# Final row chunk of the second layer's FFN finished in two column halves: last down-projection matmuls, post-norm statistics, residual update and output store

A Trainium2 kernel in raw Bass, reviewed for correctness before it was run.

## The reference

~~~python
import jax, jax.numpy as jnp
from jax import lax
import numpy as np
D_MODEL = 1024
BATCH = 1
SEQ = 512
DEPTH = 2
N_MIXERS = 2
SSD_EXPAND = 2
D_INNER = SSD_EXPAND * D_MODEL
HEAD_DIM = 64
N_SSD_HEADS = D_INNER // HEAD_DIM
N_SSD_GROUPS = 4
HEADS_PER_GROUP = N_SSD_HEADS // N_SSD_GROUPS
D_STATE = 128
SSD_CONV = 4
CHUNK = 128
D_XBC = D_INNER + 2 * N_SSD_GROUPS * D_STATE
D_IN_PROJ = D_INNER + D_XBC + N_SSD_HEADS
DT_MIN = 1e-3
DT_MAX = 1e-1
A_MIN = 1.0
A_MAX = 16.0
POOL_WINDOWS = (2, 4, 8, 16)
N_POOL_GROUPS = len(POOL_WINDOWS)
POOL_GROUP_DIM = D_MODEL // N_POOL_GROUPS
D_FF = 2816
FFN_CONV = 3
EPS = 1e-6
kernel_name = 'hybrid_ssd_pool_convffn_trunk'
def rms_norm(x, w):
    xf = x.astype(jnp.float32)
    xf = xf * lax.rsqrt(jnp.mean(xf * xf, axis=-1, keepdims=True) + EPS)
    return (xf * w.astype(jnp.float32)).astype(x.dtype)
def causal_depthwise_conv(x, w, b):
    k = w.shape[0]
    y = lax.conv_general_dilated(x, w[:, None, :].astype(x.dtype), window_strides=(1,),
                                 padding=[(k - 1, 0)],
                                 dimension_numbers=('NWC', 'WIO', 'NWC'),
                                 feature_group_count=x.shape[-1])
    return y + b.astype(x.dtype)
def segsum_decay(a_cum):
    q = a_cum.shape[-1]
    mask = jnp.tril(jnp.ones((q, q), dtype=bool))
    diff = a_cum[..., :, None] - a_cum[..., None, :]
    return jnp.exp(jnp.where(mask, diff, -jnp.inf))
def ssd_chunked(xh, dt, a, bm, cm):
    b, l, h, p = xh.shape
    g, n = bm.shape[2], bm.shape[3]
    r = h // g
    nc = l // CHUNK
    xf = xh.astype(jnp.float32).reshape(b, nc, CHUNK, g, r, p)
    dtc = dt.reshape(b, nc, CHUNK, g, r)
    bc = bm.astype(jnp.float32).reshape(b, nc, CHUNK, g, n)
    cc = cm.astype(jnp.float32).reshape(b, nc, CHUNK, g, n)
    a_dt = jnp.moveaxis(dtc * a.reshape(g, r), 2, -1)
    a_cum = jnp.cumsum(a_dt, axis=-1)
    xdt = xf * dtc[..., None]
    decay = segsum_decay(a_cum)
    cb = jnp.einsum('bclgn,bcsgn->bcgls', cc, bc)
    y_diag = jnp.einsum('bcgls,bcgrls,bcsgrp->bclgrp', cb, decay, xdt)
    decay_to_end = jnp.exp(a_cum[..., -1:] - a_cum)
    states = jnp.einsum('bcsgn,bcgrs,bcsgrp->bcgrpn', bc, decay_to_end, xdt)
    chunk_decay = jnp.exp(a_cum[..., -1])
    def step(carry, inp):
        st, dec = inp
        return carry * dec[..., None, None] + st, carry
    h0 = jnp.zeros((b, g, r, p, n), jnp.float32)
    _, prev = lax.scan(step, h0, (jnp.moveaxis(states, 1, 0), jnp.moveaxis(chunk_decay, 1, 0)))
    prev = jnp.moveaxis(prev, 0, 1)
    y_off = jnp.einsum('bclgn,bcgrpn,bcgrl->bclgrp', cc, prev, jnp.exp(a_cum))
    return (y_diag + y_off).reshape(b, l, h, p)
def ssd_mixer(u, w_in, conv_w, conv_b, dt_bias, a_log, d_skip, norm_w, w_out):
    b, l, _ = u.shape
    zxbcdt = u @ w_in.astype(u.dtype)
    z, xbc, dt = jnp.split(zxbcdt, [D_INNER, D_INNER + D_XBC], axis=-1)
    xbc = jax.nn.silu(causal_depthwise_conv(xbc, conv_w, conv_b))
    xs, bm, cm = jnp.split(xbc, [D_INNER, D_INNER + N_SSD_GROUPS * D_STATE], axis=-1)
    xh = xs.reshape(b, l, N_SSD_HEADS, HEAD_DIM)
    bm = bm.reshape(b, l, N_SSD_GROUPS, D_STATE)
    cm = cm.reshape(b, l, N_SSD_GROUPS, D_STATE)
    dt = jax.nn.softplus(dt.astype(jnp.float32) + dt_bias.astype(jnp.float32))
    a = -jnp.exp(a_log.astype(jnp.float32))
    y = ssd_chunked(xh, dt, a, bm, cm)
    y = y + d_skip.astype(jnp.float32)[:, None] * xh.astype(jnp.float32)
    y = y.reshape(b, l, D_INNER) * jax.nn.silu(z.astype(jnp.float32))
    yg = y.reshape(b, l, N_SSD_GROUPS, D_INNER // N_SSD_GROUPS)
    yg = yg * lax.rsqrt(jnp.mean(yg * yg, axis=-1, keepdims=True) + EPS)
    y = (yg.reshape(b, l, D_INNER) * norm_w.astype(jnp.float32)).astype(u.dtype)
    return y @ w_out.astype(u.dtype)
def pool_mixer(u, w_pool, scale):
    b, l, d = u.shape
    uf = u.astype(jnp.float32)
    cs = jnp.pad(jnp.cumsum(uf, axis=1), ((0, 0), (1, 0), (0, 0)))
    pos = jnp.arange(1, l + 1, dtype=jnp.float32)[None, :, None]
    groups = []
    for k, w in enumerate(POOL_WINDOWS):
        cg = cs[..., k * POOL_GROUP_DIM:(k + 1) * POOL_GROUP_DIM]
        lagged = jnp.pad(cg, ((0, 0), (w - 1, 0), (0, 0)))[:, :l]
        mean = (cg[:, 1:] - lagged) / jnp.minimum(pos, float(w))
        groups.append(mean - uf[..., k * POOL_GROUP_DIM:(k + 1) * POOL_GROUP_DIM])
    mixed = jnp.stack(groups, axis=2)
    out = jnp.einsum('blgc,gcd->blgd', mixed, w_pool.astype(jnp.float32)).reshape(b, l, d)
    return (out * scale.astype(jnp.float32)).astype(u.dtype)
def conv_ffn(u, w_up, conv_w, conv_b, w_down):
    h = u @ w_up.astype(u.dtype)
    h = causal_depthwise_conv(h, conv_w, conv_b)
    gate, val = jnp.split(h, 2, axis=-1)
    return (jax.nn.silu(gate) * val) @ w_down.astype(u.dtype)
def setup_inputs(seed: int = 0) -> dict:
    key = jax.random.key(seed)
    ks = jax.random.split(key, 24)
    n_ssd = (DEPTH + N_MIXERS - 1) // N_MIXERS
    n_pool = DEPTH // N_MIXERS
    nrm = jax.random.normal
    x = nrm(ks[0], (BATCH, SEQ, D_MODEL), jnp.float32)
    ssd_w_in = nrm(ks[1], (n_ssd, D_MODEL, D_IN_PROJ), jnp.float32) * D_MODEL ** -0.5
    ssd_conv_w = nrm(ks[2], (n_ssd, SSD_CONV, D_XBC), jnp.float32) * SSD_CONV ** -0.5
    ssd_conv_b = nrm(ks[3], (n_ssd, D_XBC), jnp.float32) * 0.01
    u = jax.random.uniform(ks[4], (n_ssd, N_SSD_HEADS), jnp.float32)
    dt0 = jnp.exp(u * (np.log(DT_MAX) - np.log(DT_MIN)) + np.log(DT_MIN))
    ssd_dt_bias = dt0 + jnp.log(-jnp.expm1(-dt0))
    ssd_a_log = jnp.log(jax.random.uniform(ks[5], (n_ssd, N_SSD_HEADS), jnp.float32, A_MIN, A_MAX))
    ssd_d = 1.0 + 0.1 * nrm(ks[6], (n_ssd, N_SSD_HEADS), jnp.float32)
    ssd_norm_w = 1.0 + 0.1 * nrm(ks[7], (n_ssd, D_INNER), jnp.float32)
    ssd_w_out = nrm(ks[8], (n_ssd, D_INNER, D_MODEL), jnp.float32) * D_INNER ** -0.5
    pool_w = nrm(ks[9], (n_pool, N_POOL_GROUPS, POOL_GROUP_DIM, POOL_GROUP_DIM), jnp.float32) * POOL_GROUP_DIM ** -0.5
    pool_scale = 1.0 + 0.1 * nrm(ks[10], (n_pool, D_MODEL), jnp.float32)
    ffn_w_up = nrm(ks[11], (DEPTH, D_MODEL, 2 * D_FF), jnp.float32) * D_MODEL ** -0.5
    ffn_conv_w = nrm(ks[12], (DEPTH, FFN_CONV, 2 * D_FF), jnp.float32) * FFN_CONV ** -0.5
    ffn_conv_b = nrm(ks[13], (DEPTH, 2 * D_FF), jnp.float32) * 0.01
    ffn_w_down = nrm(ks[14], (DEPTH, D_FF, D_MODEL), jnp.float32) * D_FF ** -0.5
    norm_mix_pre = 1.0 + 0.1 * nrm(ks[15], (DEPTH, D_MODEL), jnp.float32)
    norm_mix_post = 1.0 + 0.1 * nrm(ks[16], (DEPTH, D_MODEL), jnp.float32)
    norm_ffn_pre = 1.0 + 0.1 * nrm(ks[17], (DEPTH, D_MODEL), jnp.float32)
    norm_ffn_post = 1.0 + 0.1 * nrm(ks[18], (DEPTH, D_MODEL), jnp.float32)
    return {'x': x, 'ssd_w_in': ssd_w_in, 'ssd_conv_w': ssd_conv_w, 'ssd_conv_b': ssd_conv_b,
            'ssd_dt_bias': ssd_dt_bias, 'ssd_a_log': ssd_a_log, 'ssd_d': ssd_d,
            'ssd_norm_w': ssd_norm_w, 'ssd_w_out': ssd_w_out, 'pool_w': pool_w,
            'pool_scale': pool_scale, 'ffn_w_up': ffn_w_up, 'ffn_conv_w': ffn_conv_w,
            'ffn_conv_b': ffn_conv_b, 'ffn_w_down': ffn_w_down, 'norm_mix_pre': norm_mix_pre,
            'norm_mix_post': norm_mix_post, 'norm_ffn_pre': norm_ffn_pre,
            'norm_ffn_post': norm_ffn_post}
def reference(x, ssd_w_in, ssd_conv_w, ssd_conv_b, ssd_dt_bias, ssd_a_log, ssd_d,
              ssd_norm_w, ssd_w_out, pool_w, pool_scale, ffn_w_up, ffn_conv_w, ffn_conv_b,
              ffn_w_down, norm_mix_pre, norm_mix_post, norm_ffn_pre, norm_ffn_post):
    for i in range(DEPTH):
        j = i // N_MIXERS
        h = rms_norm(x, norm_mix_pre[i])
        if i % N_MIXERS == 0:
            mix = ssd_mixer(h, ssd_w_in[j], ssd_conv_w[j], ssd_conv_b[j], ssd_dt_bias[j],
                            ssd_a_log[j], ssd_d[j], ssd_norm_w[j], ssd_w_out[j])
        else:
            mix = pool_mixer(h, pool_w[j], pool_scale[j])
        x = x + rms_norm(mix, norm_mix_post[i])
        f = conv_ffn(rms_norm(x, norm_ffn_pre[i]), ffn_w_up[i], ffn_conv_w[i], ffn_conv_b[i],
                     ffn_w_down[i])
        x = x + rms_norm(f, norm_ffn_post[i])
    return x
_drawn_inputs = setup_inputs
def setup_inputs(seed=0):
    import zlib
    import numpy as np
    out = dict(_drawn_inputs(seed))
    spreads = {}
    factors = {'ssd_conv_b': 4.5, 'ffn_conv_b': 5.133}
    for name, (base, spread) in spreads.items():
        noise = np.random.default_rng([zlib.crc32(name.encode()), seed]).standard_normal(out[name].shape)
        drawn = base * np.exp(spread * noise) if base else spread * noise
        out[name] = __import__('jax').numpy.asarray(drawn.astype(out[name].dtype))
    for name, factor in factors.items():
        out[name] = (out[name] * factor).astype(out[name].dtype)
    return out
~~~

## The kernel before

This version passed the check below.

Parts that the change does not touch are left out, as marked.

~~~python
from contextlib import ExitStack
import concourse.bass as bass
from concourse import mybir
F32 = mybir.dt.float32
F32R = mybir.dt.float32r
ALU = mybir.AluOpType
ACT = mybir.ActivationFunctionType
P = 128
EPS = 1e-6
POOL_WINDOWS = (2, 4, 8, 16)
EDGE = 16
def hybrid_trunk(nc, x, ssd_w_in, ssd_conv_w, ssd_conv_b, ssd_dt_bias, ssd_a_log, ssd_d, ssd_norm_w,
                 ssd_w_out, pool_w, pool_scale, ffn_w_up, ffn_conv_w, ffn_conv_b, ffn_w_down,
                 norm_mix_pre, norm_mix_post, norm_ffn_pre, norm_ffn_post, out):
    T, D = x.shape[1:]
    DB = D // P
    NCH = T // P
    HALF = T // 2
    D_INNER = ssd_w_out.shape[1]
    IB = D_INNER // P
    HEADS = ssd_a_log.shape[1]
    G = 4
    HPG = HEADS // G
    HD = D_INNER // HEADS
    D_XBC = ssd_conv_w.shape[2]
    CB = D_XBC // P
    SSD_TAPS = ssd_conv_w.shape[1]
    D_FF = ffn_w_down.shape[1]
    FB = D_FF // P
    FFN_TAPS = ffn_conv_w.shape[1]
    QPG = IB // G
    OFF = [(0, 1), (0, 2), (0, 3), (1, 2), (1, 3), (2, 3)]
    assert (T, DB, NCH, IB, HPG, HD, CB, FB) == (512, 8, 4, 16, 8, 64, 24, 22)
    SLAB = 2 * D
    BC_SLABS = (CB - IB) // 2
    X_SLABS = IB // 2
    Z_SLABS = IB // 2
    OUT_SLABS = IB // 2
    UP_SLABS = FB
    DOWN_SLABS = FB // 2
    S_BC = 0
    S_X = S_BC + BC_SLABS
    S_Z = S_X + 1
    S_OUT = S_X + X_SLABS + Z_SLABS
    S_UP = [S_OUT + OUT_SLABS, 0]
    S_DOWN = [S_UP[0] + UP_SLABS, 0]
    S_POOL = S_DOWN[0] + DOWN_SLABS
# ... lines 48 to 57 left out
    ROWS = {}
# ... lines 59 to 63 left out
    PAR_ROWS = at
    PAR_TILES = (PAR_ROWS + P - 1) // P
# ... lines 66 to 79 left out
    with ExitStack() as ctx:
        def sb(name, shape, dt=F32, scope=ctx):
            return scope.enter_context(nc.sbuf_tensor(name, shape, dt))
        def sem(name):
            return ctx.enter_context(nc.semaphore(name))
        bank = ctx.enter_context(nc.psum_tensor("bank", [P, 8, T], F32))
# ... lines 86 to 105 left out
        KB = 256
# ... lines 107 to 110 left out
        with ExitStack() as scope:
# ... lines 112 to 120 left out
            SM = [P, NCH, HEADS]
# ... lines 122 to 150 left out
            wdt_raw = sb("wdt_raw", [P, DB, HEADS], scope=scope)
            wdt_hi = sb("wdt_hi", [P, DB, HEADS], F32R, scope=scope)
            wdt_lo = sb("wdt_lo", [P, DB, HEADS], F32R, scope=scope)
        ac_dram = nc.dram_tensor("ac_dram", (HEADS, T), F32, kind="Internal").ap()
        slab_in = [sem("slab_in0"), sem("slab_in1")]
        hi_ready, lo_ready = sem("hi_ready"), sem("lo_ready")
        pool_scaled = sem("pool_scaled")
        blk_done, dt_mm, z_done = sem("blk_done"), sem("dt_mm"), sem("z_done")
        rows_used, f_done = sem("rows_used"), sem("f_done")
        consts, consts_step, win_ready = sem("consts"), sem("consts_step"), sem("win_ready")
        params_in, heads_loaded = sem("params_in"), sem("heads_loaded")
        par_T, par_ready = sem("par_T"), sem("par_ready")
        x_in = [sem(f"x_in{c}") for c in range(NCH)]
        pre_in, post_in, second_in = sem("pre_in"), sem("post_in"), sem("second_in")
        f_sq, f_rms, f_rr, t_ready, x_new = sem("f_sq"), sem("f_rms"), sem("f_rr"), sem("t_ready"), sem("x_new")
        x_sq, x_rms, x_rr, xn_ready = sem("x_sq"), sem("x_rms"), sem("x_rr"), sem("xn_ready")
        tr_done, h_hi_ready, h_ready = sem("tr_done"), sem("h_hi_ready"), sem("h_ready")
        out_stored = sem("out_stored")
        wdt_in, wdt_hi_ready, wdt_ready = sem("wdt_in"), sem("wdt_hi_ready"), sem("wdt_ready")
        dt_feat_ready, dt_T = sem("dt_feat_ready"), sem("dt_T")
        dt_vec, dt_act, cum_ready, end_ready = sem("dt_vec"), sem("dt_act"), sem("cum_ready"), sem("end_ready")
        ac_rows_mm, ac_rows_ready, ac_stored = sem("ac_rows_mm"), sem("ac_rows_ready"), sem("ac_stored")
        rows_in, fs_in = [sem("rows_in0"), sem("rows_in1")], [sem("fs_in0"), sem("fs_in1")]
        conv_tap, conv_part, conv_done, conv_silu = sem("conv_tap"), sem("conv_part"), sem("conv_done"), sem("conv_silu")
        cb_mm, diag_ready, off_ready = sem("cb_mm"), sem("diag_ready"), sem("off_ready")
        x_tok_mm, xdt_ready, xde_ready = sem("x_tok_mm"), sem("xdt_ready"), sem("xde_ready")
        diff_ready, relu_ready, exp_ready, m_ready = sem("diff_ready"), sem("relu_ready"), sem("exp_ready"), sem("m_ready")
        fs_ready, yo_mm, yd_mm, gate_ready = sem("fs_ready"), sem("yo_mm"), sem("yd_mm"), sem("gate_ready")
        y_step, y_done = sem("y_step"), sem("y_done")
        ysq_ready, ysq_added, sum_mm = sem("ysq_ready"), sem("ysq_added"), sem("sum_mm")
        grms_ready, grr_ready, spread_mm, gs_ready = sem("grms_ready"), sem("grr_ready"), sem("spread_mm"), sem("gs_ready")
        yn_ready, y_hi_ready, y_ready = sem("yn_ready"), sem("y_hi_ready"), sem("y_ready")
        gate_silu, u_ready, act_hi_ready, act_ready = sem("gate_silu"), sem("u_ready"), sem("act_hi_ready"), sem("act_ready")
        PRIMED = {
            "vector": [u_ready, act_ready],
        }
        def prime(eng, name):
# ... lines 188 to 192 left out
        def by_cols(tile):
            return tile[:].rearrange("p (k n) -> p k n", n=2 * P)
        def by_rows(tile):
            return tile[:].rearrange("p (k n) -> p k n", n=D)
        def by_group(tile):
            return tile[:].rearrange("p (g k n) -> p g k n", g=G, k=2)
        def chunked(ap, n=P):
            return ap.rearrange("p (c l) -> p c l", l=n)
        def cs(c):
            return slice(c * P, (c + 1) * P)
        ASIDE = {S_UP[0]: 0, S_UP[0] + 1: 1, S_POOL: 0, S_UP[1]: 1}
        def w_parts(n, i=0):
            if isinstance(i, int) and n + 2 * i in ASIDE:
                return wf_hi[ASIDE[n + 2 * i]], wf_lo[ASIDE[n + 2 * i]]
            return w_hi[n % 2], w_lo[n % 2]
        def load(sp, n, source, view, i=0):
            if n >= 2:
                sp.wait_ge(lo_ready, n - 1 + 2 * i)
            sp.dma_start(view(raw[n % 2]), source).then_inc(slab_in[n % 2], 16)
        def split_hi(act, n, i=0, freed=None):
            act.wait_ge(slab_in[n % 2], 16 * (n // 2 + 1) + 16 * i)
            if freed is not None:
                act.wait_ge(*freed)
            act.activation(w_parts(n, i)[0][:], raw[n % 2][:], ACT.Copy).then_inc(hi_ready, 1)
        def split_lo(dve, n, i=0):
            dve.wait_ge(hi_ready, n + 1 + 2 * i)
            hi, lo = w_parts(n, i)
            dve.tensor_tensor(lo[:], raw[n % 2][:], hi[:].bitcast(F32), ALU.subtract).then_inc(lo_ready, 1)
        def three_passes(pe, dst, wh, wl, xh, xl, first, last, **kw):
            pe.matmul(dst, wh, xh, start=first, stop=False, **kw)
            pe.matmul(dst, wh, xl, start=False, stop=False, **kw)
            return pe.matmul(dst, wl, xh, start=False, stop=last, **kw)
        def block_product(pe, dst, slot, j):
            wh, wl, c = by_cols(w_hi[slot]), by_cols(w_lo[slot]), slice(j * P, (j + 1) * P)
            for k in range(DB):
                mm = three_passes(pe, dst, wh[:, k, c], wl[:, k, c], h_hi[:, k, :], h_lo[:, k, :],
                                  k == 0, k == DB - 1)
            return mm
        def f_view(c):
            return bank[:, 2 * c:2 * c + 2, :].rearrange("p b n -> p (b n)")
        def f_stats_act(act, u, c):
            at = 4 * u + c + 1
            act.wait_ge(f_done, at)
            act.activation(stage[:, c, :], f_view(c), ACT.Square, accum_out=ss_f[:, u, c:c + 1]).then_inc(f_sq, 1)
            act.wait_ge(f_sq, at)
            act.activation(rms_f[:, u, c:c + 1], ss_f[:, u, c:c + 1], ACT.Sqrt, bias=eps[:, 0:1],
                           scale=1.0 / D).then_inc(f_rms, 1)
        def renew_dve(dve, u, c, post, post_ready):
            post_norm_dve(dve, u, c, post, post_ready)
            residual_dve(dve, u, c)
        def post_norm_dve(dve, u, c, post, post_ready):
            at = 4 * u + c + 1
            dve.wait_ge(f_rms, at)
            dve.reciprocal(rr_f[:, u, c:c + 1], rms_f[:, u, c:c + 1]).then_inc(f_rr, 1)
            if c == 0:
                dve.wait_ge(*post_ready)
            dve.wait_ge(f_rr, at)
            dve.scalar_tensor_tensor(stage[:, c, :], f_view(c), rr_f[:, u, c:c + 1], post[:, :], ALU.mult,
                                     ALU.mult).then_inc(t_ready, 1)
        def residual_dve(dve, u, c):
            dve.wait_ge(t_ready, 4 * u + c + 1)
            dve.tensor_tensor(xres[:, c, :], xres[:, c, :], stage[:, c, :], ALU.add).then_inc(x_new, 1)
        def root_table_act(act):
            act.activation(eps[:, 1:2], eps[:, 0:1], ACT.Sqrt)
        def x_stats_act(act, v, c):
            at = 4 * v + c + 1
            if v == 0:
                act.wait_ge(x_in[c], 16)
            else:
                act.wait_ge(x_new, 4 * (v - 1) + c + 1)
            act.activation(stage[:, c, :], xres[:, c, :], ACT.Square, accum_out=ss_x[:, v, c:c + 1]).then_inc(x_sq, 1)
            act.wait_ge(x_sq, at)
            act.activation(rms_x[:, v, c:c + 1], ss_x[:, v, c:c + 1], ACT.Sqrt, bias=eps[:, 0:1],
                           scale=1.0 / D).then_inc(x_rms, 1)
        def scale_dve(dve, v, c, pre, pre_ready):
            at = 4 * v + c + 1
            dve.wait_ge(x_rms, at)
            dve.reciprocal(rr_x[:, v, c:c + 1], rms_x[:, v, c:c + 1]).then_inc(x_rr, 1)
            if c == 0:
                dve.wait_ge(*pre_ready)
            dve.wait_ge(x_rr, at)
            dve.scalar_tensor_tensor(stage[:, c, :], xres[:, c, :], rr_x[:, v, c:c + 1], pre[:, :], ALU.mult,
                                     ALU.mult).then_inc(xn_ready, 1)
        def transposes_pe(pe, v, c):
            pe.wait_ge(xn_ready, 4 * v + c + 1)
# ... lines 278 to 288 left out
        def features_dve(dve, v, c):
            for j in range(2):
                dve.wait_ge(h_hi_ready, 8 * v + 2 * c + j + 1)
                dve.tensor_tensor(h_lo[:, 4 * j:4 * j + 4, cs(c)], chunked(bank[:, 2 * c + j, :]),
                                  h_hi[:, 4 * j:4 * j + 4, cs(c)].bitcast(F32), ALU.subtract).then_inc(h_ready, 1)
        def first_blocks_pe(pe, v, slabs, between):
            for half in range(2):
                ts = slice(half * HALF, (half + 1) * HALF)
# ... lines 297 to 311 left out
        def last_tap(act, slot, source, w, b):
            act.activation(tmp[:, slot, :], bank[:, source, :], ACT.Identity, bias=b, scale=w).then_inc(conv_tap, 1)
        def other_taps(dve, count, part, slot, source, weights):
            dve.wait_ge(conv_tap, count + 1)
            n = len(weights)
            for j, w in enumerate(weights):
# ... lines 318 to 320 left out
                dve.scalar_tensor_tensor(tmp[:, slot, back:], bank[:, source, 0:T - back], w,
                                         tmp[:, slot, back:], ALU.mult, ALU.add
                                         ).then_inc(conv_part if j < n - 1 else conv_done, 1)
        X0 = CB - IB
        BC_BANK = [0, 1, 2, 3, 4, 5, 6, 1]
# ... lines 326 to 337 left out
        def tap_act(act, n):
# ... lines 339 to 341 left out
            if n >= 4:
                act.wait_ge(conv_silu, n - 3 if n < X0 + 2 else n - 1)
            last_tap(act, conv_slot(n), conv_bank(n), col("conv_w", (SSD_TAPS - 1) * CB + xbc_of(n)),
                     col("conv_b", xbc_of(n)))
        def silu_act(act, n):
            act.wait_ge(conv_done, n + 1)
            act.activation(xbc[:, xbc_of(n), :], tmp[:, conv_slot(n), :], ACT.Silu).then_inc(conv_silu, 1)
        def taps_dve(dve, n):
            other_taps(dve, n, 2 * n, conv_slot(n), conv_bank(n),
# ... lines 351 to 353 left out
        DT_STEPS = 16
# ... lines 355 to 357 left out
        def dt_chain_act(act):
# ... lines 359 to 362 left out
            act.wait_ge(dt_act, 2)
            act.activation(e_dt[:], e_dt[:], ACT.Exp, scale=-1.0).then_inc(dt_act, 1)
            act.wait_ge(dt_vec, 2)
            act.activation(l_dt[:], u_dt[:], ACT.Ln).then_inc(dt_act, 1)
# ... lines 367 to 409 left out
        def end_factors_dve(dve):
            dve.wait_ge(dt_act, 7)
            dve.tensor_tensor(end_dt[:, 0:4:3, :], to_end[:, 0:2, :], dt[:, 0:2, :], ALU.mult).then_inc(end_ready, 1)
            dve.tensor_tensor(end_dt[:, 5, :], to_end[:, 2, :], dt[:, 2, :], ALU.mult).then_inc(end_ready, 1)
            dve.wait_ge(end_ready, 1)
            dve.tensor_tensor(end_dt[:, 1:5:3, :], end_dt[:, 0:4:3, :], chunk_decay[:, 1:3, :],
                              ALU.mult).then_inc(end_ready, 1)
            dve.wait_ge(end_ready, 3)
            dve.tensor_tensor(end_dt[:, 2, :], end_dt[:, 1, :], chunk_decay[:, 2, :], ALU.mult).then_inc(end_ready, 1)
        def dt_split_act(act):
            act.wait_ge(wdt_in, 16)
# ... lines 421 to 435 left out
        def dt_sums_pe(pe):
# ... lines 437 to 442 left out
            pe.matmul(bank[:, 2, 0:NCH * HEADS], upper[:], rhs, start=True, stop=True)
            pe.matmul(bank[:, 3, 0:NCH * HEADS], ones[:], rhs, start=True, stop=True).then_inc(cum_ready, 1)
        X_BANK, Z_BANK, TOK_BANK, YO_BANK, YD_BANK = 1, 4, 5, 6, 7
        CB_BANK = [0, 2, 3, 3]
        CB_AT = [0, 0, 0, 2 * P]
        SPREAD_BANK = [0, 0, 0, 3]
# ... lines 449 to 485 left out
        def diag_dve(dve, g):
            dve.wait_ge(cb_mm, g + 1)
            diag = chunked(cb_diag[g % 2][:, :])
            dve.tensor_tensor(diag[:, 0, :], bank[:, 0, 0:P], upper[:], ALU.mult).then_inc(diag_ready, 1)
            dve.tensor_tensor(diag[:, 1, :], bank[:, 2, 0:P], upper[:], ALU.mult).then_inc(diag_ready, 1)
            dve.tensor_tensor(diag[:, 2:4, :], chunked(bank[:, 3, :])[:, 0:3:2, :],
# ... lines 492 to 584 left out
        def decay_act(act, p):
            relu_act(act, p)
            act.wait_ge(relu_ready, p + 1)
            act.activation(decay[:, p % 2, :, :], decay[:, p % 2, :, :], ACT.Exp, scale=-1.0).then_inc(exp_ready, 1)
            act.wait_ge(fs_in[p % 2], 32 * (p // 2 + 1))
            act.activation(from_start[:, p % 2, P:], from_start[:, p % 2, P:], ACT.Exp).then_inc(fs_ready, 1)
# ... lines 591 to 595 left out
        def square_act(act, p):
            act.wait_ge(y_done, p + 1)
            if p % QPG == 0:
                if p:
                    act.wait_ge(sum_mm, p // QPG)
                act.activation(sq_sum[:, :], xbc[:, p, :], ACT.Square).then_inc(ysq_ready, 1)
            else:
                if p > 1:
                    act.wait_ge(ysq_added, squares_added(p))
                act.activation(sq[:, :], xbc[:, p, :], ACT.Square).then_inc(ysq_ready, 1)
        def add_squares_pool(pool, p):
            pool.wait_ge(ysq_ready, p + 1)
            if squares_added(p):
                pool.wait_ge(ysq_added, squares_added(p))
            pool.tensor_tensor(sq_sum[:, :], sq_sum[:, :], sq[:, :], ALU.add).then_inc(ysq_added, 1)
        def rms_act(act, g):
            act.wait_ge(sum_mm, g + 1)
            if g < G - 1:
                act.wait_ge(y_step, 3 * QPG * (g + 1) + 1)
            act.activation(group_ms[:, g, :], bank[:, sum_bank(g), 0:NCH], ACT.Sqrt, bias=eps[:, 0:1],
                           scale=1.0 / (D_INNER // G)).then_inc(grms_ready, 1)
        def group_scale_act(act, g):
            act.wait_ge(spread_mm, g + 1)
# ... lines 619 to 660 left out
        def mask_dve(dve, p):
# ... lines 662 to 664 left out
            dve.tensor_tensor(decay[:, p % 2, :, :], decay[:, p % 2, :, :],
                              cb_diag[g % 2][:, :].unsqueeze(1).to_broadcast([P, 2, T]), ALU.mult).then_inc(m_ready, 1)
        def x_dt_dve(dve, p):
            heads = slice(2 * p, 2 * p + 2)
# ... lines 669 to 672 left out
            dve.tensor_tensor(xdt[:, :].rearrange("p (c h d) -> p c h d", h=2, d=HD), tok,
                              dt[:, :, heads].unsqueeze(3).to_broadcast([P, NCH, 2, HD]),
                              ALU.mult).then_inc(xdt_ready, 1)
            if p:
                dve.wait_ge(yo_mm, p)
            else:
                dve.wait_ge(end_ready, 4)
            for c, i, n in ((0, 0, 3), (1, 3, 2), (2, 5, 1)):
                dve.tensor_tensor(xde[:, i:i + n, :].rearrange("p c (h d) -> p c h d", d=HD),
                                  tok[:, c:c + 1].to_broadcast([P, n, 2, HD]),
                                  end_dt[:, i:i + n, heads].unsqueeze(3).to_broadcast([P, n, 2, HD]),
                                  ALU.mult).then_inc(xde_ready, 1)
        def y_off_dve(dve, p):
            dve.wait_ge(fs_ready, p + 1)
            dve.wait_ge(yo_mm, p + 1)
            dve.tensor_tensor(tmp[:, 3, P:], bank[:, YO_BANK, P:], from_start[:, p % 2, P:],
                              ALU.mult).then_inc(y_step, 1)
        def y_dve(dve, p):
            dve.wait_ge(yd_mm, p + 1)
            dve.scalar_tensor_tensor(tmp[:, 2, :], xbc[:, p, :], d_pair[:, p:p + 1], bank[:, YD_BANK, :],
                                     ALU.mult, ALU.add).then_inc(y_step, 1)
            dve.wait_ge(y_step, 3 * p + 2)
            dve.tensor_tensor(tmp[:, 2, P:], tmp[:, 2, P:], tmp[:, 3, P:], ALU.add).then_inc(y_step, 1)
            dve.wait_ge(y_step, 3 * p + 3)
            dve.wait_ge(gate_ready, p + 1)
            dve.tensor_tensor(xbc[:, p, :], tmp[:, 2, :], gate[:, :], ALU.mult).then_inc(y_done, 1)
        def grr_dve(dve, g):
            dve.wait_ge(grms_ready, g + 1)
            dve.reciprocal(group_ms[:, g, :], group_ms[:, g, :]).then_inc(grr_ready, 1)
        def norm_dve(dve, p):
            dve.wait_ge(gs_ready, p // QPG + 1)
            dve.wait_ge(ysq_ready, p + 1)
            dve.scalar_tensor_tensor(xbc[:, p, :], xbc[:, p, :], col("ssd_norm", p), group_scale[:, :], ALU.mult,
                                     ALU.mult).then_inc(yn_ready, 1)
        def y_lo_dve(dve, s):
            dve.wait_ge(y_hi_ready, s + 1)
            dve.tensor_tensor(y_lo[s % 2][:, :, :], xbc[:, 2 * s:2 * s + 2, :], y_hi[s % 2][:, :, :].bitcast(F32),
                              ALU.subtract).then_inc(y_ready, 1)
        def scan_dve(dve, k):
# ... lines 712 to 734 left out
            if k == IB - 2:
                y_lo_dve(dve, 1)
        def rows_chunk(pe, n, xs, c, first=False, last=False, between=None):
            wh, wl = (by_rows(t) for t in w_parts(n))
            for k, (xh, xl) in enumerate(xs):
                for x, w, start, stop in ((xh, wh, first and k == 0, False), (xh, wl, False, False),
                                          (xl, wh, False, last and k == 1)):
                    for j in range(2):
                        mm = pe.matmul(bank[:, 2 * c + j, :], x[:, cs(c)], w[:, k, j * T:(j + 1) * T],
                                       start=start, stop=stop)
                if between is not None and k == 0:
                    between()
            return mm
        def first_rows(pe, n, xs, banks_read):
            for c in range(NCH):
                if c == 2:
                    pe.wait_ge(*banks_read)
                mm = rows_chunk(pe, n, xs, c, first=True)
            mm.then_inc(rows_used, 1)
        def next_rows(pe, n, xs):
            for c in range(NCH):
                mm = rows_chunk(pe, n, xs, c)
            mm.then_inc(rows_used, 1)
        def last_rows(pe, n, xs, ready, chunk0=None, chunk1=None):
            rows_chunk(pe, n, xs[0], 0)
            rows_chunk(pe, n, xs[0], 1)
            pe.wait_ge(lo_ready, n + 2)
            pe.wait_ge(*ready)
            for c in range(2):
                rows_chunk(pe, n + 1, xs[1], c, last=True).then_inc(f_done, 1)
            rows_chunk(pe, n, xs[0], 2)
            rows_chunk(pe, n + 1, xs[1], 2, last=True).then_inc(f_done, 1)
            if chunk0 is not None:
                chunk0()
            rows_chunk(pe, n, xs[0], 3)
            rows_chunk(pe, n + 1, xs[1], 3, last=True, between=chunk1).then_inc(f_done, 1)
        def out_xs(s):
            return [(y_hi[s % 2][:, k, :], y_lo[s % 2][:, k, :]) for k in range(2)]
        def out_chunk(pe, s, c):
            return rows_chunk(pe, S_OUT + s, out_xs(s), c, first=s == 0)
        def out_open_pe(pe):
            pe.wait_ge(y_step, 3 * IB - 1)
            out_chunk(pe, 0, 3)
            sums_pe(pe, G - 1)
            pe.wait_ge(gate_ready, IB)
            out_chunk(pe, 0, 2)
            spread_pe(pe, G - 1)
            out_chunk(pe, 1, 3)
            pe.wait_ge(gs_ready, G)
            out_chunk(pe, 0, 1).then_inc(rows_used, 1)
            out_chunk(pe, 1, 2)
            out_chunk(pe, 1, 1).then_inc(rows_used, 1)
        def out_pe(pe):
            for s in range(2, OUT_SLABS - 1):
                pe.wait_ge(lo_ready, S_OUT + s + 1)
                pe.wait_ge(y_ready, s + 1)
                if s < OUT_SLABS - 2:
                    next_rows(pe, S_OUT + s, out_xs(s))
                else:
                    last_rows(pe, S_OUT + s, [out_xs(s), out_xs(s + 1)], (y_ready, OUT_SLABS),
                              lambda: transposes_pe(pe, 1, 0), lambda: transposes_pe(pe, 1, 1))
        def down_xs(s):
            return [(act_hi[:, 2 * s + k, :], act_lo[:, 2 * s + k, :]) for k in range(2)]
        def down_pe(pe, l, chunk0=None, chunk1=None):
            for s in range(DOWN_SLABS - 1):
                n = S_DOWN[l] + s
                pe.wait_ge(lo_ready, n + 1)
                pe.wait_ge(act_ready, 1 + FB * l + 2 * s + 2)
                if s == 0:
                    first_rows(pe, n, down_xs(0), (conv_done, CONV0[l] + 2 * FB))
                elif s < DOWN_SLABS - 2:
                    next_rows(pe, n, down_xs(s))
                else:
                    last_rows(pe, n, [down_xs(s), down_xs(s + 1)], (act_ready, 1 + FB * l + FB), chunk0, chunk1)
        CONV0 = [CB, CB + 2 * FB]
        PART0 = [2 * CB, 2 * CB + 2 * FB]
        def up_bank(i, q):
            return q if isinstance(i, int) and i == 0 else 4 + q
        def up_pe(pe, l, i):
            for s in range(2):
                pe.wait_ge(lo_ready, S_UP[l] + s + 1 + 2 * i)
                for j in range(2):
                    q = 2 * s + j
                    if not isinstance(i, int) or i > 1:
                        pe.wait_ge(conv_done, CONV0[l] + q - 3 + 4 * i)
                    block_product(pe, bank[:, 4 + q, :], (S_UP[l] + s) % 2, j).then_inc(blk_done, 1)
        def up_act(act, l, i):
            for s in range(2):
                if not (isinstance(i, int) and i == 0):
                    freed = (blk_done, CB + 2 * FB * l + 2 * s + 4 * i)
                    if l == 0 and isinstance(i, int) and 2 * i + s + 1 < 4:
                        freed = (f_done, 4)
                    split_hi(act, S_UP[l] + s + 1, i, freed)
                for j in range(2):
                    q, blk = 2 * s + j, s * FB + j
                    act.wait_ge(blk_done, CB + 2 * FB * l + q + 1 + 4 * i)
                    if s == 0:
                        act.wait_ge(u_ready, 1 + FB * l + 2 * i)
                    else:
                        act.wait_ge(act_ready, 1 + FB * l + 2 * i)
                    last_tap(act, q, up_bank(i, q), col("ffn_w", (l * FFN_TAPS + FFN_TAPS - 1) * 2 * FB + blk + 2 * i),
                             col("ffn_b", l * 2 * FB + blk + 2 * i))
                if s == 0:
                    for j in range(2):
                        act.wait_ge(conv_done, CONV0[l] + j + 1 + 4 * i)
                        act.activation(tmp[:, j, :], tmp[:, j, :], ACT.Silu).then_inc(gate_silu, 1)
            for j in range(2):
                act.wait_ge(u_ready, 1 + FB * l + j + 1 + 2 * i)
                act.activation(act_hi[:, bass.ds(2 * i + j, 1), :].rearrange("p a l -> p (a l)"),
                               tmp[:, 2 + j, :], ACT.Copy).then_inc(act_hi_ready, 1)
        def up_dve(dve, l, i):
            for s in range(2):
# ... lines 847 to 853 left out
            for j in range(2):
                dve.wait_ge(gate_silu, FB * l + j + 1 + 2 * i)
                dve.wait_ge(conv_done, CONV0[l] + 2 + j + 1 + 4 * i)
                dve.tensor_tensor(tmp[:, 2 + j, :], tmp[:, j, :], tmp[:, 2 + j, :], ALU.mult).then_inc(u_ready, 1)
            for j in range(2):
                blk = bass.ds(2 * i + j, 1)
                dve.wait_ge(act_hi_ready, FB * l + j + 1 + 2 * i)
                dve.tensor_tensor(act_lo[:, blk, :].rearrange("p a l -> p (a l)"), tmp[:, 2 + j, :],
                                  act_hi[:, blk, :].rearrange("p a l -> p (a l)").bitcast(F32),
                                  ALU.subtract).then_inc(act_ready, 1)
        def down_freed(l, s):
            return (blk_done, CB + 2 * FB * l + 2 * FB) if s == 1 else (rows_used, 6 + 9 * l + s - 1)
# ... lines 866 to 884 left out
        def pool_group_pe(pe, c):
# ... lines 886 to 889 left out
            for w in range(G):
                dst = bank[:, 2 * c + w // 2, (w % 2) * HALF:(w % 2 + 1) * HALF]
                for k in range(2):
# ... lines 893 to 895 left out
                    mm = pe.matmul(dst, xl, wh[:, w, k, :], start=False, stop=k == 1)
            mm.then_inc(f_done, 1)
        def pool_weights_dve(dve):
            dve.wait_ge(slab_in[S_POOL % 2], 16 * (S_POOL // 2 + 1))
            dve.wait_ge(second_in, 48)
            w = by_group(raw[S_POOL % 2])
            scale = pool_scale_b[:, :].rearrange("p (g n) -> p g n", g=G).unsqueeze(2).to_broadcast([P, G, 2, HALF])
            dve.tensor_tensor(w, w, scale, ALU.mult).then_inc(pool_scaled, 1)
        def row_of(src, l):
            return src[l:l + 1, :].to_broadcast([P, D])
        block = ctx.enter_context(nc.Block())
        @block.sync
        def _(sp):
            def load_x(c):
                sp.dma_start(xres[:, c, :], x_chunks[c]).then_inc(x_in[c], 16)
            load_x(0)
            sp.dma_start(pre_b[:, :], row_of(norm_mix_pre, 0)).then_inc(pre_in, 16)
# ... lines 913 to 918 left out
            for j, src in enumerate((ssd_dt_bias, ssd_a_log, ssd_d)):
                sp.dma_start(heads_in[:, j, :], src[0:1, :].to_broadcast([P, HEADS])).then_inc(heads_loaded, 16)
            sp.dma_start(post_b[:, :], row_of(norm_mix_post, 0)).then_inc(post_in, 16)
            for s in range(2, BC_SLABS):
                load(sp, s, w_in_slabs[Z_SLABS + X_SLABS + s], by_cols)
# ... lines 924 to 951 left out
            for l in range(2):
# ... lines 953 to 956 left out
                if l == 0:
                    sp.wait_ge(t_ready, 4)
                    sp.dma_start(post_b[:, :], row_of(norm_ffn_post, 0)).then_inc(post_in, 16)
                    sp.wait_ge(xn_ready, 8)
                    sp.dma_start(pre_b[:, :], row_of(norm_mix_pre, 1)).then_inc(pre_in, 16)
                else:
                    sp.wait_ge(t_ready, 8)
                    sp.dma_start(post_b[:, :], row_of(norm_ffn_post, 1)).then_inc(post_in, 16)
                with sp.Fori(3, UP_SLABS // 2) as i:
                    for s in range(2):
                        up_slab(s, i)
                for s in range(DOWN_SLABS):
                    load(sp, S_DOWN[l] + s, w_down_slabs[l][s], by_rows)
                if l == 0:
                    sp.wait_ge(rows_used, 6 + 8)
                    for tile, src, row in ((pool_scale_b, pool_scale, 0), (post2_b, norm_mix_post, 1),
                                           (pre2_b, norm_ffn_pre, 1)):
                        sp.dma_start(tile[:, :], row_of(src, row)).then_inc(second_in, 16)
                    load(sp, S_POOL, w_pool_slab, by_group)
            for c in range(NCH):
                sp.wait_ge(x_new, 12 + c + 1)
                sp.dma_start(out_chunks[c], xres[:, c, :]).then_inc(out_stored, 16)
            sp.wait_ge(out_stored, 16 * NCH)
        @block.gpsimd
        def _(pool):
            n = [0]
            def step(ins):
                n[0] += 1
                ins.then_inc(consts_step, 1)
                pool.wait_ge(consts_step, n[0])
            pool.memset(par_rows[:, PAR_TILES - 1, :], 0.0).then_inc(consts, 1)
            pool.memset(eps[:], EPS).then_inc(consts, 1)
            step(pool.memset(ident[:], 0.0))
            pool.affine_select(out=ident[:], in_=ident[:], compare_op=ALU.not_equal, fill=1.0, base=0,
                               pattern=[[-1, P]], channel_multiplier=1).then_inc(consts, 1)
            step(pool.memset(ones[:], 1.0))
            pool.affine_select(out=upper[:], in_=ones[:], compare_op=ALU.is_ge, fill=0.0, base=0,
                               pattern=[[1, P]], channel_multiplier=-1).then_inc(consts, 1)
            pool.wait_ge(consts, 4)
            for g, w in enumerate(POOL_WINDOWS):
                step(pool.memset(win_main[:, g, :], 1.0 / w))
# ... lines 998 to 1061 left out
        def _(act):
# ... lines 1063 to 1152 left out
            split_hi(act, S_UP[1] + 1, 0, (f_done, 8))
            features_act(act, 2, 3)
            x_stats_act(act, 3, 1)
            features_act(act, 3, 0)
            features_act(act, 3, 1)
            f_stats_act(act, 2, 2)
            x_stats_act(act, 3, 2)
            f_stats_act(act, 2, 3)
            features_act(act, 3, 2)
            x_stats_act(act, 3, 3)
            split_hi(act, S_UP[1] + 2, 0)
            features_act(act, 3, 3)
            up_act(act, 1, 0)
            up_act(act, 1, 1)
            with act.Fori(2, UP_SLABS // 2) as i:
                up_act(act, 1, i)
            for s in range(1, DOWN_SLABS):
                split_hi(act, S_DOWN[1] + s, 0, down_freed(1, s))
            for c in range(NCH):
                f_stats_act(act, 3, c)
        @block.vector
        def _(dve):
            prime(dve, "vector")
            mix_pre0, ffn_pre0, mix_pre1, ffn_pre1 = (pre_in, 16), (pre_in, 32), (pre_in, 48), (second_in, 48)
            mix_post0, ffn_post0, ffn_post1 = (post_in, 16), (post_in, 32), (post_in, 48)
            scale_dve(dve, 0, 0, pre_b, mix_pre0)
            scale_dve(dve, 0, 1, pre_b, mix_pre0)
            features_dve(dve, 0, 0)
            split_lo(dve, 0)
            features_dve(dve, 0, 1)
            scale_dve(dve, 0, 2, pre_b, mix_pre0)
            split_lo(dve, 1)
            dve.wait_ge(par_T, 1)
            dve.tensor_copy(par[:, :], bank[:, 7, :]).then_inc(par_ready, 1)
            scale_dve(dve, 0, 3, pre_b, mix_pre0)
            features_dve(dve, 0, 2)
            features_dve(dve, 0, 3)
            dt_split_dve(dve)
            taps_dve(dve, 0)
# ... lines 1192 to 1261 left out
            features_dve(dve, 2, 3)
            scale_dve(dve, 3, 1, pre2_b, ffn_pre1)
            features_dve(dve, 3, 0)
            features_dve(dve, 3, 1)
            renew_dve(dve, 2, 2, post2_b, ffn_pre1)
            split_lo(dve, S_UP[1] + 1)
            scale_dve(dve, 3, 2, pre2_b, ffn_pre1)
            renew_dve(dve, 2, 3, post2_b, ffn_pre1)
            features_dve(dve, 3, 2)
            scale_dve(dve, 3, 3, pre2_b, ffn_pre1)
            features_dve(dve, 3, 3)
            split_lo(dve, S_UP[1] + 2)
            up_dve(dve, 1, 0)
            up_dve(dve, 1, 1)
            with dve.Fori(2, UP_SLABS // 2) as i:
                up_dve(dve, 1, i)
            for s in range(1, DOWN_SLABS):
                split_lo(dve, S_DOWN[1] + s)
            for c in range(NCH):
                renew_dve(dve, 3, c, post_b, ffn_post1)
_OUTPUT = (1, 512, 1024)
_INPUTS = ["x", "ssd_w_in", "ssd_conv_w", "ssd_conv_b", "ssd_dt_bias", "ssd_a_log", "ssd_d", "ssd_norm_w",
           "ssd_w_out", "pool_w", "pool_scale", "ffn_w_up", "ffn_conv_w", "ffn_conv_b", "ffn_w_down",
           "norm_mix_pre", "norm_mix_post", "norm_ffn_pre", "norm_ffn_post"]
def kernel(**inputs):
    import numpy as np
    import concourse.bacc as bacc
    from concourse.bass_utils import run_bass_kernel_spmd
    nc = bacc.Bacc("TRN2", target_bir_lowering=False, num_devices=1)
    arrays, args = {}, []
    for name in _INPUTS:
        a = np.ascontiguousarray(inputs[name])
        arrays[f"in_{name}"] = a
        args.append(nc.dram_tensor(f"in_{name}", a.shape, mybir.dt.from_np(a.dtype), kind="ExternalInput").ap())
    args.append(nc.dram_tensor("result", _OUTPUT, F32, kind="ExternalOutput").ap())
    hybrid_trunk(nc, *args)
    return run_bass_kernel_spmd(nc, [arrays], core_ids=[0]).results[0]["result"]
~~~

## The change

The change shortens the kernel's tail. The last 128-row chunk of the final down projection completes its left 512 columns (one PSUM bank) before its right 512, so ScalarE can take the left half's sum of squares while TensorE still works on the right. VectorE multiplies each half by the post-norm weight without waiting for the root. It then applies the reciprocal and the residual in one fused instruction per half, and each half is stored as soon as it is ready.

~~~diff
--- before.py
+++ after.py
@@ -165,8 +165,10 @@
         f_sq, f_rms, f_rr, t_ready, x_new = sem("f_sq"), sem("f_rms"), sem("f_rr"), sem("t_ready"), sem("x_new")
         x_sq, x_rms, x_rr, xn_ready = sem("x_sq"), sem("x_rms"), sem("x_rr"), sem("xn_ready")
         tr_done, h_hi_ready, h_ready = sem("tr_done"), sem("h_hi_ready"), sem("h_ready")
         out_stored = sem("out_stored")
+        half_done, half_sq, half_part, half_scaled, half_out = (sem("half_done"), sem("half_sq"), sem("half_part"),
+                                                                sem("half_scaled"), sem("half_out"))
         wdt_in, wdt_hi_ready, wdt_ready = sem("wdt_in"), sem("wdt_hi_ready"), sem("wdt_ready")
         dt_feat_ready, dt_T = sem("dt_feat_ready"), sem("dt_T")
         dt_vec, dt_act, cum_ready, end_ready = sem("dt_vec"), sem("dt_act"), sem("cum_ready"), sem("end_ready")
         ac_rows_mm, ac_rows_ready, ac_stored = sem("ac_rows_mm"), sem("ac_rows_ready"), sem("ac_stored")
@@ -236,8 +238,38 @@
             act.activation(stage[:, c, :], f_view(c), ACT.Square, accum_out=ss_f[:, u, c:c + 1]).then_inc(f_sq, 1)
             act.wait_ge(f_sq, at)
             act.activation(rms_f[:, u, c:c + 1], ss_f[:, u, c:c + 1], ACT.Sqrt, bias=eps[:, 0:1],
                            scale=1.0 / D).then_inc(f_rms, 1)
+        LAST = NCH - 1
+        HALVES = [slice(0, T), slice(T, 2 * T)]
+        def last_stats_act(act):
+            at = 4 * 4
+            act.wait_ge(half_done, 1)
+            act.activation(stage[:, LAST, HALVES[0]], bank[:, 2 * LAST, :], ACT.Square,
+                           accum_out=ss_f[:, 3, LAST:LAST + 1]).then_inc(half_sq, 1)
+            act.wait_ge(half_sq, 1)
+            act.activation(rms_x[:, 0, 0:1], ss_f[:, 3, LAST:LAST + 1], ACT.Identity, bias=eps[:, 0:1],
+                           scale=1.0 / D).then_inc(half_part, 1)
+            act.wait_ge(f_done, at)
+            act.activation(stage[:, LAST, HALVES[1]], bank[:, 2 * LAST + 1, :], ACT.Square,
+                           accum_out=ss_x[:, 0, 0:1]).then_inc(half_sq, 1)
+            act.wait_ge(half_sq, 2)
+            act.wait_ge(half_part, 1)
+            act.activation(rms_f[:, 3, LAST:LAST + 1], ss_x[:, 0, 0:1], ACT.Sqrt, bias=rms_x[:, 0, 0:1],
+                           scale=1.0 / D).then_inc(f_rms, 1)
+        def last_renew_dve(dve, post):
+            dve.wait_ge(half_sq, 1)
+            dve.tensor_tensor(tmp[:, 0, :], bank[:, 2 * LAST, :], post[:, HALVES[0]], ALU.mult).then_inc(half_scaled, 1)
+            dve.wait_ge(half_sq, 2)
+            dve.tensor_tensor(tmp[:, 1, :], bank[:, 2 * LAST + 1, :], post[:, HALVES[1]],
+                              ALU.mult).then_inc(half_scaled, 1)
+            dve.wait_ge(f_rms, 4 * 4)
+            dve.reciprocal(rr_f[:, 3, LAST:LAST + 1], rms_f[:, 3, LAST:LAST + 1]).then_inc(f_rr, 1)
+            dve.wait_ge(f_rr, 4 * 4)
+            for h in range(2):
+                dve.wait_ge(half_scaled, h + 1)
+                dve.scalar_tensor_tensor(xres[:, LAST, HALVES[h]], tmp[:, h, :], rr_f[:, 3, LAST:LAST + 1],
+                                         xres[:, LAST, HALVES[h]], ALU.mult, ALU.add).then_inc(half_out, 1)
         def renew_dve(dve, u, c, post, post_ready):
             post_norm_dve(dve, u, c, post, post_ready)
             residual_dve(dve, u, c)
         def post_norm_dve(dve, u, c, post, post_ready):
@@ -754,9 +786,18 @@
         def next_rows(pe, n, xs):
             for c in range(NCH):
                 mm = rows_chunk(pe, n, xs, c)
             mm.then_inc(rows_used, 1)
-        def last_rows(pe, n, xs, ready, chunk0=None, chunk1=None):
+        def rows_by_half(pe, n, xs, c):
+            wh, wl = (by_rows(t) for t in w_parts(n))
+            for j in range(2):
+                ts = HALVES[j]
+                for k, (xh, xl) in enumerate(xs):
+                    pe.matmul(bank[:, 2 * c + j, :], xh[:, cs(c)], wh[:, k, ts], start=False, stop=False)
+                    pe.matmul(bank[:, 2 * c + j, :], xh[:, cs(c)], wl[:, k, ts], start=False, stop=False)
+                    mm = pe.matmul(bank[:, 2 * c + j, :], xl[:, cs(c)], wh[:, k, ts], start=False, stop=k == 1)
+                mm.then_inc(half_done if j == 0 else f_done, 1)
+        def last_rows(pe, n, xs, ready, chunk0=None, chunk1=None, halved=False):
             rows_chunk(pe, n, xs[0], 0)
             rows_chunk(pe, n, xs[0], 1)
             pe.wait_ge(lo_ready, n + 2)
             pe.wait_ge(*ready)
@@ -766,9 +807,12 @@
             rows_chunk(pe, n + 1, xs[1], 2, last=True).then_inc(f_done, 1)
             if chunk0 is not None:
                 chunk0()
             rows_chunk(pe, n, xs[0], 3)
-            rows_chunk(pe, n + 1, xs[1], 3, last=True, between=chunk1).then_inc(f_done, 1)
+            if halved:
+                rows_by_half(pe, n + 1, xs[1], 3)
+            else:
+                rows_chunk(pe, n + 1, xs[1], 3, last=True, between=chunk1).then_inc(f_done, 1)
         def out_xs(s):
             return [(y_hi[s % 2][:, k, :], y_lo[s % 2][:, k, :]) for k in range(2)]
         def out_chunk(pe, s, c):
             return rows_chunk(pe, S_OUT + s, out_xs(s), c, first=s == 0)
@@ -804,9 +848,10 @@
                     first_rows(pe, n, down_xs(0), (conv_done, CONV0[l] + 2 * FB))
                 elif s < DOWN_SLABS - 2:
                     next_rows(pe, n, down_xs(s))
                 else:
-                    last_rows(pe, n, [down_xs(s), down_xs(s + 1)], (act_ready, 1 + FB * l + FB), chunk0, chunk1)
+                    last_rows(pe, n, [down_xs(s), down_xs(s + 1)], (act_ready, 1 + FB * l + FB), chunk0, chunk1,
+                              l == 1)
         CONV0 = [CB, CB + 2 * FB]
         PART0 = [2 * CB, 2 * CB + 2 * FB]
         def up_bank(i, q):
             return q if isinstance(i, int) and i == 0 else 4 + q
@@ -972,12 +1017,15 @@
                     for tile, src, row in ((pool_scale_b, pool_scale, 0), (post2_b, norm_mix_post, 1),
                                            (pre2_b, norm_ffn_pre, 1)):
                         sp.dma_start(tile[:, :], row_of(src, row)).then_inc(second_in, 16)
                     load(sp, S_POOL, w_pool_slab, by_group)
-            for c in range(NCH):
+            for c in range(LAST):
                 sp.wait_ge(x_new, 12 + c + 1)
                 sp.dma_start(out_chunks[c], xres[:, c, :]).then_inc(out_stored, 16)
-            sp.wait_ge(out_stored, 16 * NCH)
+            for h in range(2):
+                sp.wait_ge(half_out, h + 1)
+                sp.dma_start(out_chunks[LAST][:, HALVES[h]], xres[:, LAST, HALVES[h]]).then_inc(out_stored, 16)
+            sp.wait_ge(out_stored, 16 * (LAST + 2))
         @block.gpsimd
         def _(pool):
             n = [0]
             def step(ins):
@@ -1167,10 +1215,11 @@
             with act.Fori(2, UP_SLABS // 2) as i:
                 up_act(act, 1, i)
             for s in range(1, DOWN_SLABS):
                 split_hi(act, S_DOWN[1] + s, 0, down_freed(1, s))
-            for c in range(NCH):
+            for c in range(LAST):
                 f_stats_act(act, 3, c)
+            last_stats_act(act)
         @block.vector
         def _(dve):
             prime(dve, "vector")
             mix_pre0, ffn_pre0, mix_pre1, ffn_pre1 = (pre_in, 16), (pre_in, 32), (pre_in, 48), (second_in, 48)
@@ -1276,10 +1325,11 @@
             with dve.Fori(2, UP_SLABS // 2) as i:
                 up_dve(dve, 1, i)
             for s in range(1, DOWN_SLABS):
                 split_lo(dve, S_DOWN[1] + s)
-            for c in range(NCH):
+            for c in range(LAST):
                 renew_dve(dve, 3, c, post_b, ffn_post1)
+            last_renew_dve(dve, post_b)
 _OUTPUT = (1, 512, 1024)
 _INPUTS = ["x", "ssd_w_in", "ssd_conv_w", "ssd_conv_b", "ssd_dt_bias", "ssd_a_log", "ssd_d", "ssd_norm_w",
            "ssd_w_out", "pool_w", "pool_scale", "ffn_w_up", "ffn_conv_w", "ffn_conv_b", "ffn_w_down",
            "norm_mix_pre", "norm_mix_post", "norm_ffn_pre", "norm_ffn_post"]
~~~

## The check

The check is the build for the chip, then a run in the instruction-level simulator with its race detector on. The run must end, and the outputs must be finite and agree with the reference within bounds. The ways it can end:

A. it passes
B. a data race: two accesses to the same memory (SBUF, PSUM or DRAM) that nothing orders, a PSUM bank conflict among them
C. a semaphore race: a wait that different increments can meet, or an increment or clear that is not ordered with a wait and can change what the wait sees
D. deadlock or hang: instructions wait on each other for ever, whether the build finds the cycle, the simulator stops, or the run times out
E. NaN or inf turns up in an output or on the way
F. wrong values: finite, but they differ from the reference by more than the check allows
G. a read of memory that was never written or still holds another tile's data, or an access out of bounds
H. the build refuses the kernel: no space, an operand or instruction that the hardware rules do not allow, or a check of the builder such as low-precision accumulation
I. the chip stops the program with an error

## The review, before the run

**PSUM banks 6 and 7.** Chunk 3 occupies `bank[:, 6, :]` and `bank[:, 7, :]`. `rows_by_half` issues the same six products per bank as `rows_chunk`, all with `start=False`. The groups were opened by `first_rows`, and `stop=k == 1` falls on the last product of each bank. `mm.then_inc(half_done if j == 0 else f_done, 1)` sits after the `k` loop, so each increment rides on the last write to its bank.

ScalarE reads bank 6 after `half_done` 1 while TensorE writes bank 7, which is a different bank. VectorE reads bank 6 after `half_sq` 1, once ScalarE has left it, and bank 7 after `half_sq` 2. VectorE on bank 6 beside ScalarE on bank 7 does not collide. By the Trainium skill's "PSUM — Partial Sum Buffer", a collision needs the same bank and quadrant, so no pair is exposed.

**Counts.**
- `f_done`: 12 from u = 0..2, 3 from chunks 0..2, 1 from half 1. That makes 16, matching `at = 4 * 4`.
- `f_rms` and `f_rr`: 15 from the earlier calls plus 1, against waits for 16.
- `x_new` now ends at 15, and the store loop's largest wait is 12 + 2 + 1 = 15. `t_ready` also ends at 15, and its only wait for 16 left with `residual_dve(3, 3)`.
- `half_done` 1, `half_sq` 2, `half_part` 1, `half_scaled` 2, `half_out` 2. Each has one incrementing engine, and no wait exceeds its total.
- `out_stored`: 3 + 2 stores of 16 make 80 = `16 * (LAST + 2)`.
- About 92 semaphores in all, below the 256 on the core, of which some are reserved.

**Cycles.** ScalarE needs only TensorE in its tail. VectorE needs ScalarE, and the store queue needs VectorE. Nothing waits backwards. `halved` is true only for `l == 1`. The first layer and the output projection keep `between=chunk1`, so the interleaved transposes are not lost.

**Reused scratch, the place that deserves the least trust.** `rms_x[:, 0, 0:1]` and `ss_x[:, 0, 0:1]` held the first norm's values. Their last readers were `scale_dve(0, 0)`'s reciprocal and ScalarE's own root. VectorE waited on `x_rr`, then raised `xn_ready` for TensorE, whose later work ScalarE waits on, so the overwrite is ordered. The reuse is right only if `accum_out` replaces its target. No clearing of `ss_f` or `ss_x` is visible, and the earlier version passed on slots written only by `accum_out`, which supports replacement.

`tmp[:, 0, :]` and `tmp[:, 1, :]` were last written by ScalarE's SiLU and last read by VectorE's gate product. That product raised `u_ready`, ScalarE waited on it before raising `act_hi_ready`, and VectorE waited on that. The allocation lines are omitted, so an overlap of `tmp` with another buffer cannot be excluded outright. Activations, weights and `post_b` are live beside `tmp` during the up projection. `stage` is the only plausible partner. VectorE has issued all its work on chunks 0..2 by then, though no wait here covers the last residual add, and each half of chunk 3 is covered by `half_sq`.

**`stage[:, LAST, ...]`.** It is now written after `half_done` instead of `f_done` 16. Its last reader is TensorE's transpose for v = 3, far ahead of `half_done` in TensorE order.

**Same-engine dependencies.** The square sums are read after `half_sq` 1 and 2, the partial mean after `half_part`, the reciprocal after `f_rr` 16, and `tmp` after `half_scaled`. `post_b` was already waited for in `renew_dve(3, 0)`.

**Residual and store.** `scalar_tensor_tensor` updates `xres` in place with identical input and output ranges, a form `other_taps` already uses. Each store waits for its own `half_out` count and covers disjoint columns.

**Operands.** Each VectorE instruction has at most one PSUM input. The halves are 512 fp32, one bank each. `Identity` with an AP bias is already used by `last_tap`.

**Numerics.** The root is taken of ss1/D + eps + ss2/D, so eps enters once. The output is (f·post)·rr + x, which is the old formula reordered.

Chances: A 92, B 3, C 1, D 1, E 0.5, F 1.5, G 0.5, H 0.5, I 0.

Forecast: A.

## The result

The version passed the check. It also gave the right result on a Trainium2 chip.

## An earlier try

An earlier version of this change failed with a data race:

~~~text
PsumBankConflict: PSUM bank conflict (core 0): Activation READ(bank) and the earlier DVE READ(bank) both use PSUM bank 6, partitions 0-31, and nothing orders them: the earlier instruction is DVE instruction #764 and engine Activation is only synchronized with DVE instructions through #754. Two engines may not access one 2048-byte PSUM bank within the same 32-partition quadrant at the same time, reads included and whether or not their bytes overlap (here partitions 0-127 on DVE and 0-127 on Activation): the bank is one single-ported RAM per partition and the hardware does not arbitrate. On trn2 the NEFF runs to completion and NRT reports TRAINIUM_NC_ERROR_TYPE_PSUM_COLLISION (NRT_EXEC_COMPLETED_WITH_ERR, code 1004), a colliding read can return corrupted data and a colliding Activation or DVE write is mostly dropped; measured for every pairing of a PE write, an Activation read or write and a DVE read or write in one block, clean across quadrants and across banks. Order the two with a semaphore wait, or put them on different banks. (neuron-cc's scheduler fences such pairs, in a pass concourse does not run; Tile serializes the accesses to each PSUM bank.)
[cut]
~~~

From that version to this one:

~~~diff
--- before.py
+++ after.py
@@ -251,21 +251,21 @@
                            scale=1.0 / D).then_inc(half_part, 1)
             act.wait_ge(f_done, at)
             act.activation(stage[:, LAST, HALVES[1]], bank[:, 2 * LAST + 1, :], ACT.Square,
                            accum_out=ss_x[:, 0, 0:1]).then_inc(half_sq, 1)
             act.wait_ge(half_sq, 2)
             act.wait_ge(half_part, 1)
             act.activation(rms_f[:, 3, LAST:LAST + 1], ss_x[:, 0, 0:1], ACT.Sqrt, bias=rms_x[:, 0, 0:1],
                            scale=1.0 / D).then_inc(f_rms, 1)
         def last_renew_dve(dve, post):
-            dve.wait_ge(half_done, 1)
+            dve.wait_ge(half_sq, 1)
             dve.tensor_tensor(tmp[:, 0, :], bank[:, 2 * LAST, :], post[:, HALVES[0]], ALU.mult).then_inc(half_scaled, 1)
-            dve.wait_ge(f_done, 4 * 4)
+            dve.wait_ge(half_sq, 2)
             dve.tensor_tensor(tmp[:, 1, :], bank[:, 2 * LAST + 1, :], post[:, HALVES[1]],
                               ALU.mult).then_inc(half_scaled, 1)
             dve.wait_ge(f_rms, 4 * 4)
             dve.reciprocal(rr_f[:, 3, LAST:LAST + 1], rms_f[:, 3, LAST:LAST + 1]).then_inc(f_rr, 1)
             dve.wait_ge(f_rr, 4 * 4)
             for h in range(2):
                 dve.wait_ge(half_scaled, h + 1)
                 dve.scalar_tensor_tensor(xres[:, LAST, HALVES[h]], tmp[:, h, :], rr_f[:, 3, LAST:LAST + 1],
                                          xres[:, LAST, HALVES[h]], ALU.mult, ALU.add).then_inc(half_out, 1)
~~~

## Why

**Banks 6 and 7, ScalarE against VectorE.** This is the riskiest place, and the earlier try decides it. The unchanged path reads `f_view(c)` on VectorE only after `dve.wait_ge(f_rms, at)`. ScalarE raises `f_rms` after its own square of the same banks, so that wait also kept the two engines apart.

The change moves the multiply by `post` ahead of the root, so it loses that order and needs another. The earlier try used `dve.wait_ge(half_done, 1)` and `dve.wait_ge(f_done, 4 * 4)`. Those are the same TensorE signals that ScalarE waits for. They order each reader after the writer but not the readers against each other.

The detector reported a ScalarE read and an earlier VectorE read of bank 6 with nothing between them. In the code, the squares and multiplies of the two halves fit that report: `bank[:, 2 * LAST, :]` is bank 6. The pair on bank 7 had the same shape, but the shown text names only bank 6.

This version waits for `half_sq` 1 and `half_sq` 2. Each is raised by ScalarE's square of the bank that VectorE then reads. The counts are unambiguous: ScalarE alone raises `half_sq`, and it waits for 1 before the second square.

**TensorE against the readers.** `rows_by_half` finishes bank 6 before it touches bank 7 for this slab. `mm.then_inc(half_done if j == 0 else f_done, 1)` sits outside the `k` loop, on the bank's last product. By the Trainium skill's "TensorE: Matmul & The Clock Gate", matmuls complete in program order, so the count covers all the earlier ones. With the increment inside the `k` loop, `half_done` would reach 1 after three of the six products, and ScalarE could read bank 6 while it was still being written (not run).

**Accumulation.** Every product in `rows_by_half` has `start=False`, and chunk 3's banks already hold the earlier slabs. Within a bank the order of the six products is unchanged. On the chip a `start=True` here would discard the earlier slabs and give finite wrong values (not run).

**The split root.** ScalarE puts ss1/D + eps into `rms_x[:, 0, 0:1]`, then takes the root of ss2/D plus that bias. Eps enters once. With `eps` as the bias of the second step, the left half's squares would be lost (not run).

**Borrowed slots.** `ss_x[:, 0, 0:1]` already held the first norm's sum. The code is right only if `accum_out` replaces its target. The pass on the simulator and the right result on the chip support that. The race detector found no conflict on `tmp`, `stage` or the two borrowed slots.

**The stores.** VectorE updates one half of `xres` and raises `half_out`. The store of that half waits for `h + 1`, and the two halves are disjoint columns. The final wait is 16 · (3 + 2) = 80, equal to the increments. Keeping the loop at `NCH` would have waited for an `x_new` of 16 that now stops at 15, and the run would hang (not run).

**Not settled.** No time for the tail is shown, before or after. No run is shown with only one of the two `half_sq` waits, so the need for the second rests on the bank rule and the code.

## On a chip

This version also gave the right result on a Trainium2 chip, so little stays open for it. A run that merely ends without an error would be weak evidence of bank order: the Trainium skill's "PSUM — Partial Sum Buffer" says colliding reads mostly return wrong data, and near the edge of the overlap do so even without the error being raised. The `half_sq` waits in the code are what make the order independent of timing.

## The review in hindsight

The forecast was right. The deciding step was "VectorE reads bank 6 after `half_sq` 1, once ScalarE has left it, and bank 7 after `half_sq` 2". It treats two reads as a possible conflict and finds the wait that separates them, which is exactly what the earlier try lacked. It also saw that the overlap left over, VectorE on bank 6 beside ScalarE on bank 7, falls on different banks.

One real flaw is the ranking. "Reused scratch, the place that deserves the least trust" went to slots whose ordering the review could trace, while the margin in the design lay in the two bank waits. The review did not say that the old order came through `f_rms` and that moving the multiply ahead of the root removed it. Comparing `post_norm_dve` with `last_renew_dve` shows that before any run. The counts of increments and waits, including 80 for `out_stored`, were worked out correctly, and the caution about the omitted `tmp` allocation was fair.

## What to carry to other kernels

When work on a PSUM bank is moved ahead of a wait, ask what else that wait ordered; a wait for a statistic may also have kept two readers of one bank apart. Two engines that both wait for the matmul's signal are ordered after the matmul but not against each other, and on trn2 reads of one bank and quadrant by two engines at the same time collide. Let the second reader wait for the first reader's completion on that same bank, once for each bank. When a loop loses its last trip, recount every semaphore that the trip used to raise.
